# A change to a kernel

A Trainium2 kernel in raw Bass. Each change is traced through the code before it is run; then its result is given, and at the end why.

## The inputs

From the reference program:

~~~python
D_MODEL = 1024
BATCH = 1
SEQ = 256
DEPTH = 2
HEAD_DIM = 64
N_HEADS_A = D_MODEL // (2 * HEAD_DIM)
N_HEADS_B = D_MODEL // (2 * HEAD_DIM)
N_HEADS_C = D_MODEL // (2 * HEAD_DIM)
A_WIDTH = N_HEADS_A * HEAD_DIM
B_WIDTH = N_HEADS_B * HEAD_DIM
HYB_IN = 3 * A_WIDTH + 3 * B_WIDTH + N_HEADS_B
DIFF_QK = 2 * N_HEADS_C * HEAD_DIM
DIFF_V = N_HEADS_C * 2 * HEAD_DIM
D_FF = 2816
CONV_WIDTH = 3
ROPE_THETA = 10000.0
DILATED_PATTERNS = ((128, 1), (512, 4), (2048, 16))
BLOCK_Q = 128
NORM_EPS = 1e-6
SUBLN_EPS = 1e-5
N_EVEN = (DEPTH + 1) // 2
N_ODD = DEPTH // 2
CHUNK = 64
Q_BLOCK = 128
EPS = 1e-6
A_HEADS = 8
A_NOPE = 64
A_ROPE = 32
A_VDIM = 64
A_QLORA = 256
A_KVLORA = 128
B_HEADS = 4
B_DIM = 64
POOL_WINDOWS = (2, 4, 8, 16)
POOL_CH = 64
A_WIDTH_2 = A_HEADS * A_VDIM
B_WIDTH_2 = B_HEADS * B_DIM
C_WIDTH = len(POOL_WINDOWS) * POOL_CH
D_MIX = A_WIDTH_2 + B_WIDTH_2 + C_WIDTH
A_IN = A_QLORA + A_KVLORA + A_ROPE
B_IN = 3 * B_WIDTH_2
D_IN = A_IN + B_IN + C_WIDTH
def setup_inputs(seed=0):
    out = dict(first_inputs(seed))
    for name, value in second_inputs(seed + 1).items():
        if name != "x":
            out[name + "_2"] = value
    return out
def setup_inputs(seed=0):
    import zlib
    import numpy as np
    out = dict(_drawn_inputs(seed))
    spreads = {}
    factors = {'q_norm_g_2': 5.3,
     'kv_norm_g_2': 3.049,
     'final_g_2': 21.821,
     'pool_scale_2': 2.824,
     'b_group_2': 15.222}
    for name, (base, spread) in spreads.items():
        noise = np.random.default_rng([zlib.crc32(name.encode()), seed]).standard_normal(out[name].shape)
        drawn = base * np.exp(spread * noise) if base else spread * noise
        out[name] = __import__('jax').numpy.asarray(drawn.astype(out[name].dtype))
    for name, factor in factors.items():
        out[name] = (out[name] * factor).astype(out[name].dtype)
    return out
~~~

## The kernel

This version passes the check below. Parts that the changes do not touch are left out, as marked.

~~~python
import math
import numpy as np
import concourse.bass as bass
from concourse import mybir
from contextlib import ExitStack
F32 = mybir.dt.float32
F32R = mybir.dt.float32r
ALU = mybir.AluOpType
ACT = mybir.ActivationFunctionType
AX = mybir.AxisListType
P = 128
S = 256
NT = S // P
D = 1024
KT = D // P
HD = 64
# ... lines 17 to 26 left out
AHEAD = 2
NEG = -1e30
EPS = 1e-6
# ... lines 30 to 32 left out
MLA_SCALE = float(MLA_QK) ** -0.5
# ... lines 34 to 87 left out
SMALL, SMALL_N = _columns([
# ... lines 89 to 103 left out
HALVES = {False: [(0, 0), (0, 1), (1, 0), (1, 1)], True: [(0, 0), (1, 0), (0, 1), (1, 1)]}
# ... lines 105 to 109 left out
def build(nc, x, stream, router, small, const, fgain, out):
    es = ExitStack()
    with es:
        def sb(name, shape, dt=F32):
            return es.enter_context(nc.sbuf_tensor(name, shape, dt))
        def sem(name):
# ... lines 116 to 159 left out
        dT = rope_b[0:HD, :, :].rearrange("p t d -> p (t d)").rearrange("p (g s) -> p g s", g=4)
# ... lines 161 to 163 left out
        sml = sb("small_sb", [P, SMALL_N])
# ... lines 165 to 169 left out
        msq = sb("msq", [P, 16])
        cssq = sb("c_ssq", [P, 4])
        crs = sb("c_rstd", [P, 4])
        hss = sb("head_ssq", [P, 16])
        hrs = sb("head_rstd", [P, 16])
        gain_sub = sb("gain_sub", [P, 1])
        gained_ssq = sb("gained_ssq", [P, NT, 2])
        both_rstd = sb("both_rstd", [P, NT])
# ... lines 178 to 183 stand in the diff
        f_w = [s[:, i * S:(i + 1) * S] for s, i in ((spare_c, 1), (spare_c, 2), (spare_s, 0), (spare_s, 1),
                                                    (spare_c, 0), (spare_s, 2))]
        rope_flat, stick_flat = (a[:, :, :].rearrange("p t d -> p (t d)") for a in (rope_a, sT))
# ... lines 187 to 223 left out
        route_i = sb("route_integers", [P, 32], mybir.dt.int32)
        zero = sb("zero", [P, P], F32R)
        B = [es.enter_context(nc.psum_tensor(f"bank{i}", [P, 512], F32)) for i in range(8)]
# ... lines 227 to 233 stand in the diff
        pool_step = sem("pool_step")
        t_done, t_high, t_low = map(sem, ("t_done", "t_high_ready", "t_low_ready"))
        h_ready, bank_done = sem("h_ready"), sem("bank_done")
        dve_step, act_step = sem("dve_step"), sem("act_step")
        qk_tok_ready, qk_tr, qkT_ready, v_ready = map(sem, ("qk_tok_ready", "qk_transposed", "qkT_ready", "v_ready"))
        rows_done, fmask_ready = sem("forget_rows_done"), sem("forget_mask_ready")
        f_z, f_neg, f_ln, negc_ready = map(sem, ("forget_z_ready", "forget_neg_ready", "forget_ln_ready", "neg_c_ready"))
        s_done, nm_ready, p_ready, p_tr, pT_ready, pv_done, o_done = map(sem, (
            "scores_done", "neg_max_ready", "probs_ready", "probs_transposed", "probsT_ready", "pv_done", "o_done"))
        hss_ready, hrs_ready, lam_sum, lam_exp = map(sem, ("head_ssq_ready", "head_rstd_ready", "lam_sum", "lam_exp"))
        row_done, row_ready, gate_ready = map(sem, ("rstd_row_done", "rstd_row_ready", "gate_ready"))
        conv_init, conv_ready, silu_ready, hid_ready, g_high, g_low = map(sem, (
            "conv_init", "conv_ready", "silu_ready", "hid_ready", "hid_high_ready", "hid_low_ready"))
        m_silu, m_hid, m_tr, m_turned = map(sem, (
            "expert_silu_ready", "expert_hid_ready", "expert_hid_transposed", "expert_hid_turned"))
        zero_ready = sem("zero_ready")
        slot_in = [[sem(f"expert_part_in{i}_{half}") for half in range(2)] for i in range(SLOTS)]
        part_used = sem("expert_part_used")
        lanes_ready, place_done, pick_ready, turner_ready, spread_done, spread_ready, comb_ready, route_ready = map(sem, (
            "lanes_ready", "places_done", "pick_ready", "turner_ready", "spread_done", "spread_ready", "combine_ready",
            "route_ready"))
        tok_high_ready, tok_low_ready, gx_done, x_even, x_odd = map(sem, (
            "tok_high_ready", "tok_low_ready", "slots_gathered", "slots_even_ready", "slots_odd_ready"))
        ys_half_done, ys_high_ready, ys_ready, sc_done = map(sem, (
            "result_half_done", "result_high_ready", "result_ready", "scatter_done"))
        over_turn = [sem(f"overflow_turn{l}") for l in range(LAYERS)]
        over_in = [sem(f"overflow_chunk_in{l}") for l in range(LAYERS)]
        c_ssq_ready, c_rstd_ready, c_tok_ready, mla_group, mla_q_copied = map(sem, (
            "c_ssq_ready", "c_rstd_ready", "c_tok_ready", "mla_group_done", "mla_q_copied"))
        z_done, na_ready, nexp_ready, ln_ready, sp_ready, cum_done, d_ready, a_ready, spv_done = map(sem, (
            "stick_z_done", "stick_na_ready", "stick_exp_ready", "stick_ln_ready", "stick_sp_ready", "stick_cum_done",
            "stick_d_ready", "stick_a_ready", "stick_pv_done"))
        pool_d, pool_dT, pool_y = map(sem, ("pool_d_done", "pool_dT_ready", "pool_y_done"))
        router_in, router_high, router_low = map(sem, ("router_in", "router_high_ready", "router_low_ready"))
        r_products, r_bias = sem("router_products_done"), sem("router_bias_done")
        r_sub, r_exp, r_dif, r_exp2 = map(sem, (
            "router_sub_ready", "router_exp_ready", "router_dif_ready", "router_exp2_ready"))
        block = es.enter_context(nc.Block())
        def cs(name, a=0, b=None):
            lo, hi = CONST[name]
            return con[:, lo + a:hi if b is None else lo + b]
        def ps(name, a=0, b=None):
            lo, hi = SMALL[name]
            return sml[:, lo + a:hi if b is None else lo + b]
        ident = cs("ident")
        @block.sync
        def _(sync):
# ... lines 281 to 291 stand in the diff
            sync.dma_start(con[:, CONST_HEAD:], const[:, CONST_HEAD:]).then_inc(const_in, 16)
            sync.dma_start(fg[:, :], fgain[0]).then_inc(fg_in, 16)
            sync.dma_start(both_gain[:, :], fgain[0][0:1, :].rearrange("a (k p) -> p (a k)", p=P),
                           allow_slow_non_contiguous=True).then_inc(gain_in, 16)
# ... lines 296 to 304 left out
            def load_part(l, i):
# ... lines 306 to 316 left out
                elif at == 12:
                    sync.wait_ge(ssq_ready, 4 * (7 + 2 * l))
# ... lines 319 to 343 left out
        def _(pool):
            step = [0]
            def link(ins):
                step[0] += 1
                ins.then_inc(pool_step, 1)
                pool.wait_ge(pool_step, step[0])
            pool.wait_ge(head_in, 16)
            norm = [0]
            def rms(by_half=False, final=False, latent=False):
                order = HALVES[by_half]
                norm[0] += 1
                for t in range(NT):
                    pool.wait_ge(ssq_ready, 4 * norm[0] - 3 + order.index((t, 1)))
                    link(nc.gpsimd.tensor_scalar(msq[:, t:t + 1], ssq[:, t, 0:1], ssq[:, t, 1:2], EPS, ALU.add, ALU.add))
                    nc.gpsimd.tensor_tensor(rstd[:, t:t + 1], msq[:, t:t + 1], cs("minus_half", 0, 1), ALU.pow)\
# ... lines 359 to 378 stand in the diff
            pool.wait_ge(const_in, 16)
            for j in range(8):
                pool.wait_ge(hss_ready, j + 1)
                cols = slice(2 * j, 2 * j + 2)
                link(nc.gpsimd.tensor_scalar(msq[:, cols], hss[:, cols], 1.0 / P, SUB_EPS, ALU.mult, ALU.add))
                nc.gpsimd.tensor_tensor(hrs[:, cols], msq[:, cols], cs("minus_half", 0, 2), ALU.pow).then_inc(hrs_ready, 1)
            rms(True)
            rms(False, True)
            for l in range(LAYERS):
                if l:
                    pool.wait_ge(part_used, last_part(14) + 1)
                pool.dma_start(router_raw, router[l]).then_inc(router_in, 16)
                if l:
# ... lines 392 to 401 stand in the diff
                    for e in range(NE):
                        pool.wait_ge(over_turn[l], 3 + 12 * e if e else 1)
# ... lines 404 to 407 left out
        def _(act):
            step = [0]
            norm = [0]
            def link(ins):
                step[0] += 1
                ins.then_inc(act_step, 1)
                act.wait_ge(act_step, step[0])
            def split(c, off=0):
                u = c % RING
                if S_LAYER[1] <= c < S_LAYER[1] + RING:
                    act.wait_ge(part_used, last_part(RING + u) + 1)
                if c >= RING or not isinstance(off, int):
                    act.wait_ge(chunk_used, off * RING + (c - RING + 1))
                n = WIDTH.get(c, CH) // 2
                for half in range(2):
                    cols = slice(half * n, half * n + n)
                    act.wait_ge(half_in[u][half], (off + c // RING) * 16 + 16)
                    nc.scalar.activation(wh[:, u, cols], raw[:, u, cols], ACT.Copy).then_inc(w_high, 1)
            def rms(additions, by_half=False, pieces=range(4)):
                for i, (t, half) in enumerate(HALVES[by_half]):
# ... lines 428 to 434 left out
                    nc.scalar.activation(tok[:, t, cols], h[:, t, cols], ACT.Square, scale=float(D) ** -0.5,
                                         accum_out=ssq[:, t, half:half + 1]).then_inc(ssq_ready, 1)
            def squares_of_gained():
                for i, (t, half) in enumerate(HALVES[False]):
                    act.wait_ge(gained_ready, i + 1)
                    cols = slice(half * 512, half * 512 + 512)
                    nc.scalar.activation(tok[:, t, cols], v[:, t, cols], ACT.Square, scale=float(D) ** -0.5,
                                         accum_out=gained_ssq[:, t, half:half + 1]).then_inc(ssq_ready, 1)
# ... lines 443 to 458 left out
            def copy_v(c, banks, at, factor=None, norm=None):
                act.wait_ge(chunk_used, c + 1)
                if factor is not None:
                    act.wait_ge(rstd_ready, 2 * norm + 2)
                for t in range(NT):
                    scale = 1.0 if factor is None else factor[:, t:t + 1]
                    nc.scalar.activation(v[:, t, at:at + 512], B[banks + t][:, :], ACT.Copy, scale=scale).then_inc(v_ready, 1)
# ... lines 466 to 498 left out
            def plain(c0, n):
                for c in range(c0, c0 + n):
                    split(c + AHEAD)
# ... lines 502 to 539 left out
            def moe(l):
# ... lines 541 to 593 left out
                    act.wait_ge(turn_is, 3 + 12 * NE)
                if l + 1 < LAYERS:
                    split(S_LAYER[l + 1])
# ... lines 597 to 606 stand in the diff
            act.wait_ge(f_neg, 1)
            link(nc.scalar.activation(f_w[2], f_w[1], ACT.Exp))
            nc.scalar.activation(f_w[3], f_w[2], ACT.Ln, bias=1.0).then_inc(f_ln, 1)
# ... lines 610 to 612 left out
            plain(C_HYB_OUT, 3)
# ... lines 614 to 621 left out
            split(C_FFN[0] - 1 + AHEAD)
# ... lines 623 to 635 left out
            plain(C_DIFF_OUT, 3)
            ffn_high(1)
            split(C_FFN[1] - 1 + AHEAD)
            glu(1)
            for l in range(LAYERS):
                c0 = S_LAYER[l]
                factor, norm = ((both_rstd, 5), (rstd, 7))[l]
                if l == 0:
                    raw_high(t_layer(0, 0), 4, lambda k: both_gain[:, k:k + 1], c0 - 1)
                    plain(c0, 1)
                    squares_of_gained()
                    plain(c0 + 1, 1)
                else:
                    high(t_layer(l, 0), xh, lambda k: ps("norm1_g", l * KT + k, l * KT + k + 1), c0)
                    rms(5 + 2 * l)
                    plain(c0, 2)
                act.wait_ge(chunk_used, c0 + 2)
                for t in range(NT):
                    for j, (a, b) in enumerate(((0, 256), (256, 384))):
                        ins = nc.scalar.activation(c_tok[:, t, a:b], B[t][:, a:b], ACT.Square,
                                                   accum_out=cssq[:, 2 * t + j:2 * t + j + 1])
                ins.then_inc(c_ssq_ready, 1)
# ... lines 658 to 667 left out
                def mla_plain(i, at, with_v):
# ... lines 669 to 671 left out
                    for t in range(NT):
                        src = B[first + t][:, 0:512 if with_v else 384].rearrange("p (a d) -> p a d", a=4)
                        if with_v:
                            nc.scalar.activation(v[:, t, 256 * (i % 2):256 * (i % 2) + 256].rearrange("p (a d) -> p a d", a=4),
                                                 src[:, :, HD:2 * HD], ACT.Copy).then_inc(v_ready, 1)
                        nc.scalar.activation(mla_tok[i % 2][:, t, :].rearrange("p (a d) -> p a d", a=4)[:, :, 0:HD],
                                             src[:, :, 0:HD], ACT.Copy).then_inc(mla_q_copied, 1)
# ... lines 679 to 713 left out
                act.wait_ge(rstd_ready, 2 * (6 + 2 * l) + 2)
# ... lines 715 to 721 left out
        def _(dve):
            step = [0]
            tt, ts, stt = nc.vector.tensor_tensor, nc.vector.tensor_scalar, nc.vector.scalar_tensor_tensor
            def link(ins):
                step[0] += 1
                ins.then_inc(dve_step, 1)
                dve.wait_ge(dve_step, step[0])
            def split(c, off=0, halves=range(2)):
                u = c % RING
                if S_LAYER[1] <= c < S_LAYER[1] + RING:
                    dve.wait_ge(part_used, last_part(2 * RING + u) + 1)
                n = WIDTH.get(c, CH) // 2
                for half in halves:
                    cols = slice(half * n, half * n + n)
                    dve.wait_ge(w_high, off * (2 * RING) + (2 * c + half + 1))
                    tt(wl[:, u, cols], raw[:, u, cols], wh[:, u, cols].bitcast(F32), ALU.subtract).then_inc(w_low, 1)
            def plain(c0, n):
                for c in range(c0, c0 + n):
                    split(c + AHEAD)
            def normed(n):
                dve.wait_ge(rstd_ready, 2 * n + 1)
                ts(tok[:, 0, :], h[:, 0, :], rstd[:, 0:1], None, ALU.mult).then_inc(tok_ready, 1)
                dve.wait_ge(rstd_ready, 2 * n + 2)
                for half in range(2):
                    cols = slice(half * 512, half * 512 + 512)
                    ts(tok[:, 1, cols], h[:, 1, cols], rstd[:, 1:2], None, ALU.mult).then_inc(tok_ready, 1)
# ... lines 748 to 755 left out
            def rope(n, c, banks, cos, sin, norm=None):
# ... lines 757 to 761 left out
                if norm is not None:
                    dve.wait_ge(rstd_ready, 2 * norm + 2)
                for t in range(NT):
# ... lines 765 to 774 left out
                    tt(qk_tok[:, t, :], rope_a[:, t, :], rope_b[:, t, :], ALU.add).then_inc(qk_tok_ready, 1)
# ... lines 776 to 785 left out
            def attention(first, n, masks, scale, dv, diff, between=None, score_bank=0, turned_bank=6):
# ... lines 787 to 795 left out
                def probs(a):
# ... lines 797 to 801 left out
                    nc.vector.tensor_copy(prT[:, a % 2, :], B[turned_bank + a % 2][:, 0:384]).then_inc(pT_ready, 1)
                    if diff and a % 2:
                        dve.wait_ge(dve_step, step[0])
                        step[0] += 1
                        ts(rden[:, a, :], rden[:, a, :], lamb[:, 6:7], None, ALU.mult).then_inc(dve_step, 1)
# ... lines 807 to 825 left out
                def rest():
                    probs(0)
                    for a in range(n):
# ... lines 829 to 833 left out
                        if between is not None:
                            between(a)
                    dve.wait_ge(o_done, first + n)
                return start, rest
            def head_norms(a):
                if a % 2 and a >= 3:
                    j = (a - 3) // 2
                    dve.wait_ge(hrs_ready, j + 1)
                    for t in range(NT):
                        o = tok[:, t, j * P:(j + 1) * P]
                        ins = ts(o, o, hrs[:, 2 * j + t:2 * j + t + 1], None, ALU.mult)
# ... lines 845 to 847 left out
            def add_bank(t, half, c, by_rstd=False):
                if c is None:
# ... lines 850 to 854 left out
                if by_rstd:
                    stt(h[:, t, cols], B[2 * half + t][:, :], rstd[:, t:t + 1], h[:, t, cols], ALU.mult, ALU.add).then_inc(h_ready, 1)
                else:
                    tt(h[:, t, cols], h[:, t, cols], B[2 * half + t][:, :], ALU.add).then_inc(h_ready, 1)
            def out_projection(c0, between=None):
                split(c0 + AHEAD)
                split(c0 + 1 + AHEAD)
                for half in range(2):
                    add_bank(0, half, None)
                    add_bank(1, half, c0 + 2 * half + 1)
                    if half == 0:
                        between()
            def glu(l):
# ... lines 868 to 872 left out
                def tile(f, fi, u, buf):
                    w0 = sml[:, bass.ds(f + cw, 1)]
                    w1 = sml[:, bass.ds(f + (cw + FT), 1)]
                    dve.wait_ge(conv_init, fi + 1)
                    stt(conv[:, u, 1:S], gate_in[:, u, 0:S - 1], w1, conv[:, u, 1:S], ALU.mult, ALU.add)\
                        .then_inc(conv_ready, 1)
                    dve.wait_ge(conv_ready, fi * 2 + 1)
                    stt(conv[:, u, 2:S], gate_in[:, u, 0:S - 2], w0, conv[:, u, 2:S], ALU.mult, ALU.add)\
                        .then_inc(conv_ready, 1)
                    dve.wait_ge(silu_ready, fi + 1)
                    tt(hid[:, u, :], gate[:, u, :], B[4 + u][:, S:2 * S], ALU.mult).then_inc(hid_ready, 1)
# ... lines 884 to 898 stand in the diff
                        split(c + AHEAD, i * 2)
                        for u in range(2):
                            gate_times(u, c + u, i * 2)
                            if u == 0:
                                split(c + 1 + AHEAD, i * 2)
                            tile(i * 4 + (2 + 2 * j + u), i * 4 + (f0 + 2 + 2 * j + u), u, (1 + j) % 2)
                        split(c + 2 + AHEAD, i * 2)
                dve.wait_ge(rstd_ready, 4 * l + 4)
                for t, half in ((0, 0), (0, 1), (1, 0)):
                    add_bank(t, half, None, True)
            def raw_low(q, last, gain):
                split(last + AHEAD, 0, (0,))
                low(q, xl, xh, gain, range(0, 4))
                add_bank(1, 1, last, True)
                split(last + AHEAD, 0, (1,))
                low(q, xl, xh, gain, range(4, 8))
            def route(l):
                A3 = lambda j, n: rw[:, j, 0:NT * n].rearrange("p (t e) -> p t e", t=NT)
                col = lambda j: rw[:, j, 0:NT]
                wide = lambda j, n: col(j).unsqueeze(2).broadcast_to([P, NT, n])
# ... lines 919 to 921 left out
                each = lambda j, n: group(j).unsqueeze(2).broadcast_to([P, NT * NG, n])
# ... lines 923 to 929 left out
                nc.vector.tensor_copy(turner[:, :, 0:P], ident.unsqueeze(1).broadcast_to([P, NT, P]))
# ... lines 931 to 934 left out
                link(nc.vector.tensor_reduce(rl, B[0][:, 0:2 * NT * n].rearrange("p (t x n) -> p t n x", t=NT, x=2), AX.X, ALU.add))
                dve.wait_ge(rstd_ready, 2 * (6 + 2 * l) + 2)
                for t in range(NT):
                    ins = stt(rl[:, t, :], rl[:, t, :], rstd[:, t:t + 1], bias_rows, ALU.mult, ALU.add)
# ... lines 939 to 942 left out
                each_log = lambda j: A3(j, NG).unsqueeze(3).broadcast_to([P, NT, NG, EG])
# ... lines 944 to 969 left out
                nc.vector.tensor_reduce(col(12), A3(11, NG), AX.X, ALU.add).then_inc(r_dif, 1)
# ... lines 971 to 987 left out
            def picks(g):
                for t in range(NT):
                    lo = t * LANES + 4 * g
                    tt(pick[:, g % 2, t, :].rearrange("p (e j) -> p e j", e=4),
                       cs("slot", 1, CAP + 1).unsqueeze(1).broadcast_to([P, 4, CAP]),
                       pos[:, lo:lo + 4].unsqueeze(2).broadcast_to([P, 4, CAP]), ALU.is_equal).then_inc(pick_ready, 1)
            def moe(l):
# ... lines 995 to 1008 left out
                def add():
# ... lines 1010 to 1021 left out
                link(ts(f[:, 0:LANES], B[3][:, 0:LANES], float(CAP), None, ALU.is_gt))
                link(nc.vector.tensor_reduce(rw[:, 0, 0:1], f[:, 0:LANES], AX.X, ALU.max))
                lane_experts = lambda a: a.rearrange("p (j x) -> p j x", x=2)
                stt(lane_experts(share_over), pos.unsqueeze(2).broadcast_to([P, NT * LANES, 2]), float(CAP),
# ... lines 1026 to 1042 left out
                add()
                dve.wait_ge(route_ready, l + 1)
                overflow = dve.value_load(route_i[0:1, 0:1], min_val=0, max_val=1)
                with dve.If(overflow):
                    turn_is = over_turn[l]
                    nc.vector.engine_nop().then_inc(turn_is, 1)
# ... lines 1049 to 1054 left out
                    for half in range(2):
                        for t in range(NT):
                            cols = slice(half * 512, half * 512 + 512)
                            ins = tt(h[:, t, cols], h[:, t, cols], B[4 + 2 * half + t][:, :], ALU.add)
                    ins.then_inc(turn_is, 1)
                    dve.wait_ge(turn_is, 4 + 12 * NE)
                nc.vector.engine_nop().then_inc(h_ready, 4)
            def gained(n, ready):
                dve.wait_ge(fg_in, 16 * ready)
                for t in range(NT):
                    dve.wait_ge(rstd_ready, 2 * n + t + 1)
                    stt(h[:, t, :], h[:, t, :], rstd[:, t:t + 1], fg[:, :], ALU.mult, ALU.mult).then_inc(h_ready, 2)
            nc.vector.memset(zero[:, :].bitcast(F32), 0.0).then_inc(zero_ready, 1)
            nc.vector.memset(runs[:, :], 1.0)
            for t in range(NT):
                dve.wait_ge(x_in[t], 16)
# ... lines 1071 to 1080 stand in the diff
                                                    ALU.mult, ALU.add, lamb[:, j:j + 1]))
            ts(gain_sub[:, :], ps("subln"), 1.0 - LAM_INIT, None, ALU.mult).then_inc(lam_sum, 1)
            for at, n in ((0, NT * NE), (NT * NE, NT * NG)):
# ... lines 1084 to 1088 left out
            link(ts(f_w[4], f_w[0], -1.0, 0.0, ALU.mult, ALU.max))
            dve.wait_ge(f_ln, 1)
            dve.wait_ge(f_neg, 1)
            link(tt(f_w[5], f_w[4], f_w[3], ALU.add))
            link(nc.vector.memset(f_w[2], 1.0))
            nc.vector.tensor_tensor_scan(f_w[4], f_w[2], f_w[5], 0.0, ALU.mult, ALU.add)\
                .then_inc(negc_ready, 1)
            def forget_masks(first):
                for i in range(first, first + 4):
# ... lines 1098 to 1100 left out
                    tt(forget_mask[i][:, 0:P], rows[:, 0:P], cs("causal", 0, P), ALU.add)
                    tt(forget_mask[i][:, P:384], rows, cs("causal", P, 384), ALU.add).then_inc(fmask_ready, 1)
            def projections(c0, qk_first, kinds, start, between=None):
                for g in range(6):
                    c = c0 + 2 * g
                    split(c + AHEAD)
                    if g == 5:
                        start()
                    split(c + 1 + AHEAD)
                    if between is not None and g in (2, 3):
                        between(4 * (g - 2))
                    if g < 4:
                        kinds(g, qk_first + g, c + 1, 2 * (g % 2))
            def kinds0(g, n, c, banks):
                if g < 2:
                    rope(n, c, banks, *(("cos_q", "sin_q"), ("cos_k", "sin_k"))[g])
                else:
                    scaled(n, c, banks, [(0, 512, HD ** -0.5 if g == 2 else 1.0)])
            def kinds1(g, n, c, banks):
                rope(n, c, banks, *(("cos_q", "sin_q"), ("cos_k", "sin_k"))[g % 2], 2)
            start, rest = attention(0, 16, lambda a: cs("dilated") if a < 8 else forget_mask[a - 8], 1.0, HD, False)
            projections(C_HYB, 0, kinds0, start, forget_masks)
            dve.wait_ge(fmask_ready, 8)
            rest()
            nc.vector.engine_nop().then_inc(tok_ready, 2)
            low(T_L0O, xl, xh, one)
            def ffn_low(l, c0):
                gain = lambda k: ps("ffn_g", l * KT + k, l * KT + k + 1)
                q = (T_F0, T_F1)[l]
                def between():
                    split(c0 + 2 + AHEAD)
                    low(q, ffn_xl, ffn_xh, gain, range(0, 4))
                out_projection(c0, between)
                low(q, ffn_xl, ffn_xh, gain, range(4, 8))
            ffn_low(0, C_HYB_OUT)
            split(C_FFN[0] - 1 + AHEAD)
            glu(0)
            raw_low(T_L1, C_DIFF - 1, lambda k: ps("attn_g", KT + k, KT + k + 1))
            dve.wait_ge(gain_in, 16)
# ... lines 1140 to 1142 left out
            link(ts(lamb[:, 6:7], lamb[:, 5:6], -LAM_INIT, None, ALU.add))
            start, rest = attention(16, 16, lambda a: cs("causal"), 1.0, P, True, head_norms)
            projections(C_DIFF, 4, kinds1, start)
            rest()
# ... lines 1147 to 1149 left out
            split(C_FFN[1] - 1 + AHEAD)
            glu(1)
            def gained_parts(t):
                for half in range(2):
                    cols = slice(half * 512, half * 512 + 512)
                    tt(v[:, t, cols], h[:, t, cols], fg[:, cols], ALU.mult).then_inc(gained_ready, 1)
            for l in range(LAYERS):
                c0 = S_LAYER[l]
                n = 8 + 5 * l
                factor = (both_rstd, rstd)[l]
                if l == 0:
# ... lines 1161 to 1164 left out
                    plain(c0, 1)
                    gained_parts(1)
                    dve.wait_ge(rstd_ready, 10)
# ... lines 1168 to 1182 stand in the diff
                    ts(c_tok[:, t, 256:384], B[t][:, 256:384], crs[:, 2 * t + 1:2 * t + 2], None, ALU.mult)
                    kr = B[t][:, 384:416]
                    by = factor[:, t:t + 1]
                    stt(rope_a[:, t, 0:32], kr, by, cs("cos_m", 32 * t, 32 * t + 32), ALU.mult, ALU.mult)
# ... lines 1187 to 1192 stand in the diff
                    for i in range(first, first + 2):
                        dve.wait_ge(z_done, 4 * l + i + 1)
                        link(tt(zm[:, i, :], B[4 + i % 2][:, 0:384], cs("strict"), ALU.add))
                        stt(sw[:, i, :], zm[:, i, :], -1.0, zm[:, i, :], ALU.mult, ALU.min).then_inc(na_ready, 1)
                def mla_rotated(i):
                    first = MLA_BANKS[i]
                    for t in range(NT):
# ... lines 1200 to 1203 left out
                        co = cs("cos_m", 32 * t, 32 * t + 32).unsqueeze(1).broadcast_to([P, 4, 32])
                        si = cs("sin_m", 32 * t, 32 * t + 32).unsqueeze(1).broadcast_to([P, 4, 32])
# ... lines 1206 to 1208 left out
                        tt(mla_tok[i][:, t, :].rearrange("p (a d) -> p a d", a=4)[:, :, 64:96], a, b, ALU.add)\
                            .then_inc(qk_tok_ready, 1)
                def mla_shared(i):
                    for t in range(NT):
                        dve.wait_ge(mla_q_copied, 8 * l + 4 + 2 * i + t + 1)
                        nc.vector.tensor_copy(mla_tok[i][:, t, :].rearrange("p (a d) -> p a d", a=4)[:, :, 64:96],
                                              kr_tok[:, t, :].unsqueeze(1).broadcast_to([P, 4, 32]))\
# ... lines 1216 to 1220 left out
                split(c0 + 4 + AHEAD)
                split(c0 + 5 + AHEAD)
# ... lines 1223 to 1226 left out
                for i in range(4):
                    dve.wait_ge(ln_ready, 4 * l + i + 1)
                    stt(sw[:, i, :], zm[:, i, :], 0.0, sw[:, i, :], ALU.max, ALU.add).then_inc(sp_ready, 1)
# ... lines 1230 to 1233 left out
                def other_outputs(a):
                    if a == 6:
                        dve.wait_ge(pool_y, l + 1)
                        scale = ps("pool_scale", l * 256, l * 256 + 256).unsqueeze(1).broadcast_to([P, NT, 256])
# ... lines 1238 to 1240 left out
                start, rest = attention(32 + 8 * l, 8, lambda a: cs("chunked"), MLA_SCALE, HD, False, other_outputs, 2, 0)
                start()
                rest()
                nc.vector.engine_nop().then_inc(tok_ready, 2)
# ... lines 1245 to 1255 left out
        def _(pe):
# ... lines 1257 to 1311 left out
            def raw_transposes(q, additions, t, half, by_half=False):
                pe.wait_ge(h_ready, 4 * (additions - 1) + HALVES[by_half].index((t, half)) + 1)
# ... lines 1314 to 1323 left out
            def transposes(q, src, need, nk=KT, sem=None):
                pe.wait_ge(tok_ready if sem is None else sem, need)
# ... lines 1326 to 1342 left out
            def forget_rows(first):
# ... lines 1344 to 1347 left out
                for i in range(first, first + 4):
                    row = ident[0:8, i:i + 1].broadcast_to([8, P])
# ... lines 1350 to 1352 left out
            def projections(c0, n0, q, start, between=None, behind_first=None):
                for g in range(6):
# ... lines 1355 to 1361 left out
                    for j in group(c0 + 2 * g, 2, [B[b][:, :], B[b + 1][:, :]], 512, q if g == 0 else None, None,
# ... lines 1363 to 1365 left out
                        if j == 0 and g in (2, 3) and between is not None:
                            between(4 * (g - 2))
                        if j == 0 and g == 5:
# ... lines 1369 to 1375 stand in the diff
                    o = B[score_bank + a % 2]
                    q, k = operands(a)
                    for lo, hi, t in ((0, 128, 0), (128, 384, 1)):
                        ins = mm(o[:, lo:hi], q[:, t * P:(t + 1) * P], k[:, 0:hi - lo], start=True, stop=True)
                    ins.then_inc(s_done, 1)
                def turn(a):
                    pe.wait_ge(p_ready, first + a + 1)
                    if a >= 2:
                        pe.wait_ge(pT_ready, first + a - 1)
                    for j in range(3):
# ... lines 1386 to 1391 stand in the diff
                    busy(z, in_head, 256)
                    pe.wait_ge(pT_ready, first + a + 1)
                    pt = prT[:, a % 2, :]
                    mm(z[:, 0:dv], pt[:, 0:P], v_of(a, 0), start=True, stop=True)
                    mm(z[:, dv:2 * dv], pt[:, P:2 * P], v_of(a, 0), start=True, stop=False)
                    mm(z[:, dv:2 * dv], pt[:, 2 * P:3 * P], v_of(a, 1), start=False, stop=True).then_inc(pv_done, 1)
                def start():
                    scores(0)
                    scores(1)
                def rest():
                    turn(0)
                    for a in range(n):
                        if a + 2 < n:
                            scores(a + 2)
                        if between is not None:
                            between(a)
                        if a + 1 < n:
                            turn(a + 1)
                        values(a)
                    pe.wait_ge(nm_ready, first + n)
                    busy(B[score_bank], behind)
                return start, rest
# ... lines 1414 to 1435 left out
            def glu(l):
# ... lines 1437 to 1442 left out
                def first_up(c, q, additions):
# ... lines 1444 to 1455 left out
                    pe.wait_ge(rstd_ready, 4 * l + 4)
# ... lines 1457 to 1487 left out
            def moe(l):
# ... lines 1489 to 1587 left out
                mm(total, cs("ones"), chosen[1], start=False, stop=True, skip_group_check=True).then_inc(place_done, 1)
# ... lines 1589 to 1654 left out
            normed_transposes(T_L0)
            low_half(C_FB, 1)
            narrow(wh[:, C_FB, :], wl[:, C_FB, :], 8, B[2], T_L0).then_inc(chunk_used, 1)
# ... lines 1658 to 1666 stand in the diff
            def ffn_turned(q, c0, first, additions):
                def first_half():
                    for t in range(NT):
                        raw_transposes(q, additions, t, 0, True)
                out_projection(c0, first, first_half)
                raw_transposes(q, additions, 0, 1, True)
# ... lines 1673 to 1681 stand in the diff
            glu(1)
            for l in range(LAYERS):
                c0 = S_LAYER[l]
# ... lines 1685 to 1701 left out
                def stick_scores(first):
                    for i in range(first, first + 2):
# ... lines 1704 to 1706 left out
                        r = (i % 2) * HD
                        q, k = sT[r:r + HD, i // 2, :], sT[r:r + HD, 2 + i // 2, :]
                        mm(b[:, 0:S], k[:, 0:P], q, start=True, stop=True)
                        mm(b[:, S:384], k[:, P:S], q[:, P:S], start=True, stop=True).then_inc(z_done, 1)
                def stick_sums(first):
                    for i in range(first, first + 2):
# ... lines 1713 to 1716 left out
                        mm(o[:, 0:S], cs("upper"), sw[:, i, 0:S], start=True, stop=False, skip_group_check=True)
                        mm(o[:, P:S], cs("ones"), sw[:, i, S:384], start=False, stop=True, skip_group_check=True)
                        mm(o[:, S:384], cs("upper"), sw[:, i, S:384], start=True, stop=True, skip_group_check=True)\
# ... lines 1720 to 1744 left out
                pe.wait_ge(v_ready, vr + 2)
# ... lines 1746 to 1786 left out
                start, rest = attention(32 + 8 * l, 8, latent_heads, lambda a, t: v[:, t, a * HD:(a + 1) * HD], HD,
# ... lines 1788 to 1790 left out
                pe.wait_ge(v_ready, vr + 6)
# ... lines 1792 to 1872 left out
    put("inv_c", np.tile(np.array([1 / 256, 1 / 128] * 2, f), (P, 1)))
# ... lines 1874 to 1905 left out
        c0 = C_LAYER[l]
# ... lines 1907 to 1921 left out
def _small(a):
    small = np.zeros((P, SMALL_N), np.float32)
# ... lines 1924 to 1959 left out
~~~

## The check

Each version is built for the chip and then run in the instruction-level simulator with its race detector on. The run must end, and the outputs must be finite and agree with the reference within bounds. A version can fail by a data race, a semaphore race, a deadlock, NaN or inf, wrong values, a read of memory that it has not written, or a refusal by the build. The simulator fills memory that was never written with NaN and refuses most reads of bytes that still belong to an earlier tile. The race detector takes semaphore waits and drains, with what follows from them, as order. Queue order serves between TensorE's matmuls and transposes, except in the row-tile case below; on another engine it does not order a compute instruction's write after an earlier compute instruction's read, whatever the distance. It also counts as data races, when nothing orders them, two engines on one PSUM bank and 32-partition quadrant, reads included; two matmuls from different row tiles of one tiling mode into one bank and quadrant; and two Pool instructions in which different Q7 cores both read or both write the same 16 partitions, the cores being counted from each operand's start partition. A wait on an engine's compute instruction covers its earlier compute instructions. Most reads of SBUF or PSUM bytes last written under another tensor's name are refused, padding included.

## Change 1, to the kernel above

~~~diff
--- before.py
+++ after.py
@@ -178,6 +178,8 @@
         eps_msq = sb("eps_msq", [P, NT])
         eps_latent = sb("eps_latent", [P, 2 * NT])
         both_gain = sb("both_gain", [P, KT])
+        gained_msq = sb("gained_msq", [P, NT])
+        c_msq = sb("c_msq", [P, 2 * NT])
         lamb = sb("lam", [P, 8])
         lamw = rope_a[:, 0, 0:HD]
         spare_c, spare_s = (a[0:8, :, :].rearrange("p t d -> p (t d)") for a in (c_tok, sm))
@@ -227,7 +229,9 @@
         x_in = [sem(f"x_in{t}") for t in range(NT)]
         head_in, const_in, small_in, fg_in, out_done = map(sem, (
             "const_head_in", "const_in", "small_in", "fg_in", "out_done"))
-        gain_in, gained_ready = map(sem, ("gain_columns_in", "gained_ready"))
+        gain_in, gained_ready, gained_sum, c_sum_ready = map(sem, (
+            "gain_columns_in", "gained_ready", "gained_sum_ready", "c_sum_ready"))
+        eps_ready, eps_msq_ready = map(sem, ("eps_latent_ready", "eps_msq_ready"))
         half_in = [[sem(f"chunk_in{i}_{part}") for part in range(2)] for i in range(RING)]
         w_high, w_low, chunk_used = map(sem, ("w_high_ready", "w_low_ready", "chunk_used"))
         ssq_ready, rstd_ready, tok_ready = map(sem, ("ssq_ready", "rstd_ready", "tok_ready"))
@@ -281,11 +285,13 @@
             for t in range(NT):
                 sync.dma_start(h[:, t, :], x[t * P:(t + 1) * P, :]).then_inc(x_in[t], 16)
             sync.dma_start(con[:, 0:CONST_HEAD], const[:, 0:CONST_HEAD]).then_inc(head_in, 16)
+            sync.dma_start(sml[:, 0:2 * KT], small[:, 0:2 * KT]).then_inc(small_in, 16)
             n = WIDTH[C_FB] // 2
             for part in range(2):
                 sync.dma_start(raw[:, C_FB, part * n:part * n + n], stream[C_FB][:, part * n:part * n + n]).then_inc(half_in[C_FB][part], 16)
-            sync.dma_start(sml[:, :], small).then_inc(small_in, 16)
             for c in range(1, RING):
+                if c == 2:
+                    sync.dma_start(sml[:, 2 * KT:], small[:, 2 * KT:]).then_inc(small_in, 16)
                 for part in range(2):
                     cols = slice(part * CH // 2, (part + 1) * CH // 2)
                     sync.dma_start(raw[:, c, cols], stream[c][:, cols]).then_inc(half_in[c][part], 16)
@@ -359,20 +365,17 @@
                         .then_inc(rstd_ready, 1)
                     if final:
                         link(nc.gpsimd.tensor_scalar(eps_msq[:, t:t + 1], msq[:, t:t + 1], EPS, 0.0, ALU.mult, ALU.add))
+                        nc.gpsimd.engine_nop().then_inc(eps_msq_ready, 1)
                     if latent:
                         latent_eps(t, msq[:, t:t + 1])
             def latent_eps(t, mean):
                 link(nc.gpsimd.tensor_scalar(eps_latent[:, 2 * t:2 * t + 2], mean.broadcast_to([P, 2]), EPS, 0.0,
                                              ALU.mult, ALU.add))
+                nc.gpsimd.engine_nop().then_inc(eps_ready, 1)
             def rms_of_gained():
                 norm[0] += 1
-                for t in range(NT):
-                    pool.wait_ge(ssq_ready, 4 * norm[0] - 3 + HALVES[False].index((t, 1)))
-                    link(nc.gpsimd.tensor_scalar(msq[:, t:t + 1], gained_ssq[:, t, 0:1], gained_ssq[:, t, 1:2], 0.0, ALU.add, ALU.add))
-                    link(nc.gpsimd.tensor_tensor(msq[:, 8 + t:9 + t], msq[:, t:t + 1], eps_msq[:, t:t + 1], ALU.add))
-                    nc.gpsimd.tensor_tensor(both_rstd[:, t:t + 1], msq[:, 8 + t:9 + t], cs("minus_half", 0, 1), ALU.pow)\
-                        .then_inc(rstd_ready, 1)
-                    latent_eps(t, msq[:, 8 + t:9 + t])
+                pool.wait_ge(gained_sum, 1)
+                nc.gpsimd.tensor_tensor(both_rstd[:, :], gained_msq[:, :], cs("minus_half", 0, NT), ALU.pow).then_inc(rstd_ready, NT)
             rms()
             rms(True)
             rms()
@@ -392,10 +395,8 @@
                     rms(False, False, True)
                 else:
                     rms_of_gained()
-                pool.wait_ge(c_ssq_ready, l + 1)
-                link(nc.gpsimd.tensor_tensor(msq[:, 0:4], cssq[:, :], cs("inv_c"), ALU.mult))
-                link(nc.gpsimd.tensor_tensor(msq[:, 4:8], msq[:, 0:4], eps_latent[:, :], ALU.add))
-                nc.gpsimd.tensor_tensor(crs[:, :], msq[:, 4:8], cs("minus_half", 0, 4), ALU.pow).then_inc(c_rstd_ready, 1)
+                pool.wait_ge(c_sum_ready, l + 1)
+                nc.gpsimd.tensor_tensor(crs[:, :], c_msq[:, :], cs("minus_half", 0, 4), ALU.pow).then_inc(c_rstd_ready, 1)
                 rms(True)
                 pool.wait_ge(route_ready, l + 1)
                 with pool.If(pool.value_load(route_i[0:1, 0:1], min_val=0, max_val=1)):
@@ -597,10 +598,11 @@
                     split(S_LAYER[l + 1] + 1)
             rms(0)
             split(C_FB)
+            split(1)
             act.wait_ge(small_in, 16)
             high(T_L0, xh, lambda k: ps("attn_g", k, k + 1), 0)
-            split(1)
             split(AHEAD)
+            act.wait_ge(small_in, 32)
             act.wait_ge(chunk_used, C_FB + 1)
             nc.scalar.activation(f_w[0], B[2][0:8, 0:S], ACT.Identity,
                                  bias=sml[0:8, SMALL["b_f"][0]:SMALL["b_f"][1]]).then_inc(f_z, 1)
@@ -884,15 +886,17 @@
                     dve.wait_ge(g_high, fi + 1)
                     tt(gl[:, buf, u, :], hid[:, u, :], gh[:, buf, u, :].bitcast(F32), ALU.subtract).then_inc(g_low, 1)
                 f0 = l * FT
-                plain(c0, 1)
+                split(c0 + AHEAD, 0, (0,))
                 dve.wait_ge(row_done, l + 1)
                 nc.vector.tensor_copy(rstd_row, B[6][:, 0:S]).then_inc(row_ready, 1)
                 dve.wait_ge(row_ready, l + 1)
                 gate_times(0, c0, 0)
-                split(c0 + 1 + AHEAD)
+                split(c0 + AHEAD, 0, (1,))
                 tile(0, f0, 0, 0)
                 gate_times(1, c0 + 1, 0)
+                split(c0 + 1 + AHEAD, 0, (0,))
                 tile(1, f0 + 1, 1, 0)
+                split(c0 + 1 + AHEAD, 0, (1,))
                 with dve.Fori(0, (NFB - 1) // 2) as i:
                     for j in range(2):
                         c = c0 + 2 + 3 * j
@@ -1071,10 +1075,12 @@
             normed(0)
             split(C_FB)
             dve.wait_ge(head_in, 16)
+            split(1, 0, (0,))
             dve.wait_ge(small_in, 16)
             low(T_L0, xl, xh, lambda k: ps("attn_g", k, k + 1))
-            split(1)
+            split(1, 0, (1,))
             split(AHEAD)
+            dve.wait_ge(small_in, 32)
             for j in range(2):
                 lo = SMALL["lam"][0] + 2 * j * HD
                 link(nc.vector.tensor_tensor_reduce(lamw[:, :], sml[:, lo:lo + HD], sml[:, lo + HD:lo + 2 * HD], 1.0, 0.0,
@@ -1168,15 +1174,28 @@
                     for t in range(NT):
                         dve.wait_ge(gained_ready, 2 * t + 2)
                         ts(h[:, t, :], v[:, t, :], rstd[:, t:t + 1], None, ALU.mult).then_inc(h_ready, 2)
-                    plain(c0 + 1, 3)
+                    dve.wait_ge(ssq_ready, 24)
+                    link(tt(gained_msq[:, :], gained_ssq[:, :, 0], gained_ssq[:, :, 1], ALU.add))
+                    dve.wait_ge(eps_msq_ready, NT)
+                    tt(gained_msq[:, :], gained_msq[:, :], eps_msq[:, :], ALU.add).then_inc(gained_sum, 1)
+                    plain(c0 + 1, 1)
+                    dve.wait_ge(gained_sum, 1)
+                    link(ts(eps_latent[:, :].rearrange("p (t j) -> p t j", t=NT),
+                            gained_msq[:, :].unsqueeze(2).broadcast_to([P, NT, 2]), EPS, None, ALU.mult))
                 else:
                     gain = lambda k: ps("norm1_g", l * KT + k, l * KT + k + 1)
                     split(c0)
                     low(t_layer(l, 0), xl, xh, gain, range(0, 4))
                     split(c0 + 1)
                     low(t_layer(l, 0), xl, xh, gain, range(4, 8))
-                    plain(c0, 4)
+                    plain(c0, 2)
                 dve.wait_ge(rstd_ready, 2 * (5, 7)[l] + 2)
+                if l:
+                    dve.wait_ge(eps_ready, NT)
+                dve.wait_ge(c_ssq_ready, l + 1)
+                link(tt(c_msq[:, :], cssq[:, :], cs("inv_c"), ALU.mult))
+                tt(c_msq[:, :], c_msq[:, :], eps_latent[:, :], ALU.add).then_inc(c_sum_ready, 1)
+                plain(c0 + 2, 1)
                 dve.wait_ge(c_rstd_ready, l + 1)
                 for t in range(NT):
                     ts(c_tok[:, t, 0:256], B[t][:, 0:256], crs[:, 2 * t:2 * t + 1], None, ALU.mult)
@@ -1187,6 +1206,7 @@
                     stt(rope_b[:, t, 0:16], kr[:, 16:32], by, cs("sin_m", 32 * t, 32 * t + 16), ALU.mult, ALU.mult)
                     link(stt(rope_b[:, t, 16:32], kr[:, 0:16], by, cs("sin_m", 32 * t + 16, 32 * t + 32), ALU.mult, ALU.mult))
                     tt(kr_tok[:, t, :], rope_a[:, t, 0:32], rope_b[:, t, 0:32], ALU.add).then_inc(c_tok_ready, 1)
+                plain(c0 + 3, 1)
                 scaled(n, c0 + 3, 2, [(0, 256, HD ** -0.5), (256, 512, 1.0)], factor)
                 low(t_layer(l, 1), cl, ch, lambda k: ps("c_g", l * 3 + k, l * 3 + k + 1))
                 def stick_masked(first):
@@ -1369,7 +1389,8 @@
                             pe.wait_ge(qkT_ready, 2 * (n0 + 4))
                             pe.wait_ge(v_ready, n0 + 2)
                             start()
-            def attention(first, n, operands, v_of, dv, between=None, score_bank=0, turned_bank=6, in_head=0, behind=0):
+            def attention(first, n, operands, v_of, dv, between=None, score_bank=0, turned_bank=6, in_head=0, behind=0,
+                          values_in=None):
                 def scores(a):
                     if a >= 2:
                         pe.wait_ge(nm_ready, first + a - 1)
@@ -1386,6 +1407,8 @@
                         ins = nc.tensor.transpose(B[turned_bank + a % 2][:, j * P:(j + 1) * P], pr[:, a % 2, j * P:(j + 1) * P], ident)
                     ins.then_inc(p_tr, 1)
                 def values(a):
+                    if values_in is not None and a % (n // 2) == 0:
+                        pe.wait_ge(v_ready, values_in + 2 * (a // (n // 2)))
                     if a >= 2:
                         pe.wait_ge(o_done, first + a - 1)
                     z = B[4 + a % 2]
@@ -1658,9 +1681,9 @@
             def head_rows(a):
                 r = (a % 2) * HD
                 return qT[r:r + HD, a // 2, :], kT[r:r + HD, a // 2, :]
-            start, rest = attention(0, 16, head_rows, lambda a, t: v[:, t, a * HD:(a + 1) * HD], HD, behind=3)
+            start, rest = attention(0, 16, head_rows, lambda a, t: v[:, t, a * HD:(a + 1) * HD], HD, in_head=1,
+                                    behind=3, values_in=2)
             projections(C_HYB, 0, None, start, forget_rows)
-            pe.wait_ge(v_ready, 4)
             rest()
             pe.wait_ge(const_in, 16)
             transposes(T_L0O, tok, tokens_ready())
@@ -1673,9 +1696,8 @@
             ffn_turned(T_F0, C_HYB_OUT, T_L0O, 1)
             glu(0)
             start, rest = attention(16, 16, head_rows, lambda a, t: v[:, t, (a // 2) * P:(a // 2 + 1) * P], P,
-                                    behind=10)
+                                    in_head=1, behind=10, values_in=6)
             projections(C_DIFF, 4, T_L1, start, None, lambda: second_half(T_L1, 2))
-            pe.wait_ge(v_ready, 8)
             rest()
             transposes(T_L1O, tok, tokens_ready())
             ffn_turned(T_F1, C_DIFF_OUT, T_L1O, 3)
~~~

### Trace

1. Hunks in order.
- New SBUF tensors `gained_msq` [P,2] and `c_msq` [P,4].
- New semaphores `gained_sum`, `c_sum_ready`, `eps_ready`, `eps_msq_ready`.
- Sync queue: the `small` load becomes two DMAs, columns 0:16 before the C_FB chunk and 16: before chunk 2. Both increment `small_in`.
- Pool: nops that signal `eps_msq` and `eps_latent`; `rms_of_gained` and the latent variance keep only the power.
- ACT: `split(1)` moves before `high(T_L0...)`; a wait for `small_in` 32 is added.
- DVE: `glu` and the opening split by halves; a `small_in` 32 wait; the sums move here; `plain` calls are spread out.
- PE: `values_in` replaces the `v_ready` waits before `rest()`; `in_head=1` for two attentions.

2. New tensors: 8 and 16 bytes per partition of payload, so growth is small. `gained_msq` is first written by `link(tt(gained_msq...` from `gained_ssq`. `c_msq` is first written by the linked multiply. Both writes precede every read under those names.

3. Small loads. Sync issues `sml[:, 0:2 * KT]` with `.then_inc(small_in, 16)`, then two C_FB halves, two halves of chunk 1, then `sml[:, 2 * KT:]` with `.then_inc(small_in, 16)`. Between them no printed line waits. ACT and DVE wait `small_in, 16`, then read `attn_g`, and later wait 32. Can the 16 come from something other than the first DMA? The Trainium skill's DMA page says that each of up to 16 engines posts its own +1 when its part lands, that DMAs of one queue are not FIFO in completion, and that two DMAs in flight on one semaphore let a wait for the first's total pass early. Here first-load engines may have posted, say, 10 while the second load has posted 6: the value is 16 and six shares of columns 0:16 are missing.

4. Does anything force the consumers to pass 16 before the second load starts? ACT reaches the wait after `split(C_FB)` and `split(1)`, which wait on `half_in` of chunks 0 and 1. Those are other semaphores, and the sync queue does not wait on ACT or DVE there, so the second load can be outstanding at that point. Do the `half_in` waits prove the first load landed? Different DMAs on one queue give no such order by the same page. The strongly ordered semaphore write covers earlier writes of one engine, but chunk loads and the small load need not be shown to use the same set of engines, and a race check on the semaphore goes by increments, not by that. The wait for 16 can therefore be met by increments of two unordered DMAs. The question stays open as a fault. The wait for 32 is sound, because it is the full total.

5. Does the passing code use one semaphore like this? The printed loads use `x_in[t]` per tile, `head_in` against `const_in` for two pieces of `con`, and `gain_in` apart from `fg_in`. The new pair is the only printed pair with an intermediate wait while both can fly.

6. Pool nops. `link(...eps_msq...)` waits on `pool_step`, so the write is complete before `engine_nop().then_inc(eps_msq_ready, 1)`. Only `rms(False, True)` has `final`, giving 2, which equals `NT`. `eps_ready` comes only from layer 1's `rms(False, False, True)`, also 2. Both counts hold.

7. Gained sums. Norm calls before layer 0 are `rms()`, `rms(True)`, `rms()`, `rms(True)`, `rms(False, True)`: five, so 20 increments of `ssq_ready`; `squares_of_gained` adds 4 to make 24. DVE waits 24, adds, links, waits `eps_msq_ready` 2, adds in place, increments `gained_sum`. Pool waits 1 and adds `NT` to `rstd_ready`: 10 to 12, equal to the `2 * 5 + 2` wait. ACT's squares need only `gained_ready` 4, which DVE has given before waiting. No cycle.

8. Latent sums. Layer 0: DVE waits `gained_sum` 1, links `eps_latent`, then `c_ssq_ready` 1, links the multiply and adds. Pool waits `c_sum_ready` 1 and raises to the power. Layer 1: Pool writes `eps_latent` after its own `c_sum_ready` 1 wait, so DVE's layer 0 read is earlier. DVE rewrites `c_msq` after `c_rstd_ready` 1, so Pool's read is done. `crs` is rewritten after `c_sum_ready` 2, behind DVE's layer 0 uses. These orders close.

9. Moved splits. `c_ssq_ready` needs chunks c0 and c0+1, whose low halves DVE has already written; split(c0+3) still precedes it in layer 0 through `plain(c0 + 1, 1)`, and in layer 1 through `plain(c0, 2)`. Chunks c0+4 and c0+5 come later, and `scaled(n, c0 + 3...)` needs only c0+3. In `glu`, chunk c0+2 is complete before `tile(0...)`; chunk c0+3's halves come after `gate_times(1, c0 + 1, 0)`, which needs c0+1. `w_low` stays in half order. PE's loop is left out, but no printed line forms a cycle. The opening `split(1, 0, (0,))` waits `w_high` 3, which ACT now gives before `high`.

10. PE. First attention: n=16, so waits occur at a=0 for `v_ready` 2 and at a=8 for 4. Heads 0 to 7 read columns 0:512, the first pair of copies. Second: 6 and 8, and `(a // 2) * P` keeps a below 8 inside 0:512. The filler `busy(z, in_head, 256)` starts at column 256, past `2 * dv` = 256 at most. For a=0 it follows `turn(0)` and `turn(1)`, hence `p_ready`, which lies behind DVE's maxima; for a of 2 or more, `o_done` frees the bank. `busy`'s body is left out.

11. Weighing. The sums, splits and PE moves close on printed lines. The shared `small_in` does not: a wait for 16 while two unordered 16-increment DMAs can be in flight. The same gap leaves the `attn_g` read possibly early, but the ambiguous wait itself is met first. The forecast is a semaphore race on `small_in` at the opening.

Verdict before the run: it fails with a semaphore race (chance of passing: 13 in 100).

### Result

The version passed the check. It also gave the right result on a Trainium2 chip.

## Why change 1 passed

A near version failed with a data race:

~~~text
RaceCondition: Single-core race (core 0)
READ(gained_msq) without proper synchronization with prior op WRITE(gained_msq) which is DVE instruction #875, but this READ is only synchronized with DVE instructions through #874.
Prior Instruction I-4814 : DVE TensorTensor wait:S[eps_msq_ready]>=2 out=[dt.float32@gained_msq_set:[[2, 128], [1, 2]]] in=[dt.float32@gained_msq_set:[[2, 128], [1, 2]], dt.float32@eps_msq_set:[[2, 128], [1, 2]]] op=AluOpType.add  update:S[gained_sum_ready]++1
[cut]
~~~

From that version to this one:

~~~diff
--- before.py
+++ after.py
@@ -1180,6 +1180,7 @@
                     tt(gained_msq[:, :], gained_msq[:, :], eps_msq[:, :], ALU.add).then_inc(gained_sum, 1)
                     plain(c0 + 1, 1)
-                    ts(eps_latent[:, :].rearrange("p (t j) -> p t j", t=NT),
-                       gained_msq[:, :].unsqueeze(2).broadcast_to([P, NT, 2]), EPS, None, ALU.mult)
+                    dve.wait_ge(gained_sum, 1)
+                    link(ts(eps_latent[:, :].rearrange("p (t j) -> p t j", t=NT),
+                            gained_msq[:, :].unsqueeze(2).broadcast_to([P, NT, 2]), EPS, None, ALU.mult))
                 else:
                     gain = lambda k: ps("norm1_g", l * KT + k, l * KT + k + 1)
~~~

The tightest place is layer 0 on DVE. `tt(gained_msq[:, :], gained_msq[:, :], eps_msq[:, :], ALU.add).then_inc(gained_sum, 1)` writes in place, and the `eps_latent` multiply reads the result on the same engine. `dve.wait_ge(gained_sum, 1)` keeps it right.

The near version lacked that wait, and the `link` that completes `eps_latent` before its later read. Its message names the add as the prior write (DVE #875, updating `gained_sum_ready`) and a `gained_msq` read synchronised only through #874. The reader is cut off, but only two lines read the finished sum. Pool's power waits on `gained_sum`, so the reader is the `eps_latent` multiply, the only line that the repair changes. The intervening `plain(c0 + 1, 1)` waits only on ACT's `w_high`. The message decides the rule: DVE queue order does not cover this read after write. The Trainium skill's Vector page also calls such reads unsafe without a semaphore, but says one intervening DVE op removed the measured staleness, so harm on a chip is not shown here.

The `small_in` wait for 16 also holds. ACT first waits for full `half_in` counts of C_FB and chunk 1, issued after the first small load; DVE follows through `w_high`. By the DMA page, 128-partition loads use all 16 engines, and each semaphore write lands after that engine's earlier writes. The chunks' 128 partitions are likely, not printed, and how the simulator cleared this wait is not shown.

The trace in hindsight. Step 4 went wrong. It said the chunk loads and the small load "need not be shown to use the same set of engines", and concluded that the wait for 16 could be met by the second load's increments. The DMA page gives the engine count: 128 partitions mean 16. `sml` is `[P, SMALL_N]`, and the chunk loads also take all rows with `[:`. If `raw` has 128 rows, a full `half_in` count then shows that every engine has landed its part and its increment of the first small load, so `small_in` is already at least 16 when either engine reaches its wait. The page's warning in step 3 needs a wait reached with nothing ordering the first load; the printed `split(C_FB)` calls supply that order.

Step 4 also asserted how the checker judges semaphore races without a line for it. Step 8 mentioned the `gained_sum` wait but did not name it as the line everything rested on. Step 11 repeats the fault of step 4 when it calls the `attn_g` read possibly early. Step 10 read the 256 in `busy(z, in_head, 256)` as a start column, which no printed line shows, since the body of `busy` is left out.

To carry over. When one load is split into two DMAs on one semaphore, check whether earlier full waits on later loads of the same queue across the same 16 engines already prove the first part landed. When a sum moves to DVE and is read back there, look for a wait on the writing instruction or on a later DVE compute instruction, or an explicit drain, before the read.
